# A change to a kernel

A Trainium2 kernel in Tile. Each change is traced through the code before it is run; then its result is given, and at the end why.

## The inputs

From the reference program:

~~~python
D_MODEL = 1024
BATCH = 1
SEQ = 1024
DEPTH = 2
DEC_BATCH = 8
DEC_SEQ = 1
PAST_LEN = 512
PAGE_SIZE = 128
N_MIXERS = 2
N_A_LAYERS = (DEPTH + 1) // 2
N_B_LAYERS = DEPTH // 2
CHUNK = 128
D_SGU = D_MODEL
SGU_GROUPS = 8
SGU_GROUP_DIM = D_SGU // SGU_GROUPS
N_HEADS = 8
HEAD_DIM = D_MODEL // N_HEADS
N_KV_HEADS = 2
KV_GROUP = N_HEADS // N_KV_HEADS
N_IDX_HEADS = 8
IDX_DIM = 64
TOPK_MAX = 256
Q_BLOCK = 128
Q_COLS = N_HEADS * HEAD_DIM
KV_COLS = N_KV_HEADS * HEAD_DIM
QI_COLS = N_IDX_HEADS * IDX_DIM
PROJ_B = Q_COLS + 2 * KV_COLS + QI_COLS + IDX_DIM + N_IDX_HEADS
D_FF = 2816
CONV_W = 3
ALPHA = (2 * DEPTH) ** 0.25
BETA = (8 * DEPTH) ** -0.25
LN_EPS = 1e-5
N_MOD = 6
kernel_name = 'hybrid_sgu_dsa_convglu_step'
~~~

The reference program's inputs, by name, type and shape:

~~~text
x_prompt: float32 [1, 1024, 1024]
x_sample: float32 [8, 1, 1024]
cache_k: float32 [1, 40, 128, 2, 128]
cache_v: float32 [1, 40, 128, 2, 128]
cache_kidx: float32 [1, 40, 128, 64]
state_conv: float32 [2, 8, 2, 2816]
page_table: int32 [8, 4]
c_prompt: float32 [1, 1024]
c_sample: float32 [8, 1024]
w_ada: float32 [2, 1024, 6144]
b_ada: float32 [2, 6144]
ln_g: float32 [2, 2, 1024]
ln_b: float32 [2, 2, 1024]
sgu_w_in: float32 [1, 1024, 2048]
sgu_b_in: float32 [1, 2048]
sgu_norm_g: float32 [1, 1024]
sgu_norm_b: float32 [1, 1024]
sgu_w_s: float32 [1, 8, 128, 128]
sgu_b_s: float32 [1, 8, 128]
sgu_w_out: float32 [1, 1024, 1024]
dsa_w_in: float32 [1, 1024, 2120]
dsa_w_out: float32 [1, 1024, 1024]
ffn_w_up: float32 [2, 1024, 5632]
ffn_conv_w: float32 [2, 3, 2816]
ffn_conv_b: float32 [2, 2816]
ffn_w_down: float32 [2, 2816, 1024]
~~~

## The kernel

This version passes the check below. Parts that the changes do not touch are left out, as marked.

~~~python
from collections import deque
from contextlib import ExitStack
import concourse.bass as bass
import concourse.tile as tile
from concourse import mybir
from concourse._compat import with_exitstack
F32 = mybir.dt.float32
F32R = mybir.dt.float32r
I32 = mybir.dt.int32
BF = mybir.dt.bfloat16
AF = mybir.ActivationFunctionType
OP = mybir.AluOpType
AX = mybir.AxisListType
D = 1024
KT = 8
NPT = 1024
NB = 8
T = NPT + NB
F = 2816
FT = 22
ALPHA = 4.0 ** 0.25
EPS = 1e-5
CH = [(0, 384), (384, 384), (768, 264)]
NEG = -1.0e30
BIG = 3.0e38
SCALE = 128 ** -0.5
KEEP_P = 256
KEEP_S = 128
NS = 513
SLOT = 1032
PUMP = (3, 4, 4)
PKV, PQ, PL = 7, 8, 2
PLAN = [("V1", "V", (2, 4)), ("A1", "A", (3, 5)), ("V2", "V", (7,)), ("A2", "A", (6, "s"))]
WV, WA = 2, 2
SPIN = [(1, 1), (3, 3), (2, 2), (1, 1)]
LAG = (3, 3, 3, 2, 2, 2, 2, 2)
U0 = 3
SAT = (6, 0)
QE = "GV"
KEEP = (3, 3)
# ... lines 41 to 46 stand in the diff
def hybrid_step(
    ctx: ExitStack, tc: tile.TileContext,
    x_prompt, x_sample, cache_k, cache_v, cache_kidx, state_conv, page_table, c_prompt, c_sample,
    w_ada, b_ada, ln_g, ln_b, sgu_w_in, sgu_b_in, sgu_norm_g, sgu_norm_b, sgu_w_s, sgu_b_s, sgu_w_out,
    dsa_w_in, dsa_w_out, ffn_w_up, ffn_conv_w, ffn_conv_b, ffn_w_down,
    y_prompt, y_sample, o_kp, o_vp, o_kip, o_ks, o_vs, o_kis, o_sgu, o_convp, o_convs,
):
    nc = tc.nc
    V, A, G, PE, SP = nc.vector, nc.scalar, nc.gpsimd, nc.tensor, nc.sync
    big = ctx.enter_context(tc.tile_pool(name="big", bufs=1))
    rpool = ctx.enter_context(tc.tile_pool(name="rp", bufs=1))
    tp = ctx.enter_context(tc.tile_pool(name="tp", bufs=1))
    wp = ctx.enter_context(tc.tile_pool(name="wp", bufs=4))
    raws = ctx.enter_context(tc.tile_pool(name="raws", bufs=3))
    sm = ctx.enter_context(tc.tile_pool(name="sm", bufs=1))
    dram = ctx.enter_context(tc.tile_pool(name="dram", bufs=1, space=bass.MemoryType.DRAM))
    psum = ctx.enter_context(tc.tile_pool(name="psum", bufs=4, space=bass.MemoryType.PSUM))
    BUFS = {"T": 13, "P": 2, "E": 2}
    def Tt(name, dt=F32, tag="T", n=SLOT):
# ... lines 66 to 73 stand in the diff
        mm(out, w[1], x[0], False, last)
    def mm3m(out, w, x, first, last):
        mm(out, w[0], x[0], first, False)
        mm(out, w[1], x[0], False, False)
        mm(out, w[0], x[1], False, last)
    def f(ap):
        return ap.bitcast(F32)
    def split(hi, lo, src, e_hi, e_lo):
        if e_hi == "A":
            A.activation(hi, src, AF.Copy)
        elif e_hi == "G":
            G.tensor_scalar(hi, src, 1.0, 0.0, op0=OP.mult, op1=OP.add)
        else:
            V.tensor_copy(hi, src)
        (V if e_lo == "V" else G).tensor_tensor(lo, src, f(hi), op=OP.subtract)
    def load_w(src, cols, pool=None, eng="GG"):
        n = KT * cols
        raw = raws.tile([128, SLOT], F32, name="raw", tag="raw")
        SP.dma_start(raw[:, :n].rearrange("p (k c) -> p k c", k=KT), src.rearrange("(k p) c -> p k c", p=128))
        if pool:
            hi, lo = Tt("whi", F32R, pool), Tt("wlo", F32R, pool)
        else:
            hi = wp.tile([128, SLOT], F32R, name="whi", tag="W")
            lo = wp.tile([128, SLOT], F32R, name="wlo", tag="W")
        split(hi[:, :n], lo[:, :n], raw[:, :n], eng[0], eng[1])
        return (hi[:, :n].rearrange("p (k c) -> p k c", k=KT), lo[:, :n].rearrange("p (k c) -> p k c", k=KT))
    def load_rows(src, pool=None, eng="GG"):
        raw = raws.tile([128, SLOT], F32, name="raw", tag="raw")
        SP.dma_start(raw[:, :1024], src)
        if pool:
            hi, lo = Tt("whi", F32R, pool[0]), Tt("wlo", F32R, pool[1])
        else:
            hi = wp.tile([128, SLOT], F32R, name="whi", tag="W")
            lo = wp.tile([128, SLOT], F32R, name="wlo", tag="W")
        split(hi[:, :1024], lo[:, :1024], raw[:, :1024], eng[0], eng[1])
        return hi, lo
    Hh = big.tile([128, KT, T], F32R, name="Hh")
    Hl = big.tile([128, KT, T], F32R, name="Hl")
    def load_half(src, j, eng):
        raw = raws.tile([128, SLOT], F32, name="raw", tag="raw")
        SP.dma_start(raw[:, :512].rearrange("p (k c) -> p k c", k=4),
                     src[512 * j:512 * j + 512, :].rearrange("(k p) c -> p k c", p=128))
        w = wp.tile([128, SLOT], F32R, name="wh", tag="W")
        split(w[:, 0:512], w[:, 512:1024], raw[:, :512], eng[0], eng[1])
        return [w[:, 512 * i:512 * i + 512].rearrange("p (k c) -> p k c", k=4) for i in range(2)]
    fq = deque()
    def pump(n=1):
        for _ in range(n):
            if fq:
                fq.popleft()()
    def drain():
        while fq:
            fq.popleft()()
    def dense(w, cols, c, tag="A"):
        c0, n = CH[c]
        b = bank(tag)
        for k in range(KT):
            mm3(b[:cols, :n], (w[0][:, k, :cols], w[1][:, k, :cols]), (Hh[:, k, c0:c0 + n], Hl[:, k, c0:c0 + n]),
                k == 0, k == KT - 1)
        return b
    def dense_half(w, j, c, b):
# ... lines 135 to 144 left out
    G.affine_select(out=ident, in_=ident, pattern=[[-1, 128]], compare_op=OP.is_equal, fill=0.0, base=0,
                    channel_multiplier=1)
    mhalf = sm.tile([128, 1], F32, name="mhalf")
    V.memset(mhalf, -0.5)
    def tr(out, in_):
        PE.transpose(out, in_, ident[:in_.shape[0], :in_.shape[0]])
# ... lines 151 to 168 left out
    for src in rows:
        starts.append(NPAR)
        NPAR += src.shape[0]
# ... lines 172 to 174 left out
    def load_params():
        r = 0
        for src in rows:
            n, s = src.shape[0], 0
            while s < n:
                m = min(n - s, 128 - r % 128)
                i = r // 128
                A.dma_start(PROW[r % 128:r % 128 + m, i * 128:(i + 1) * 128], src[s:s + m, :])
# ... lines 183 to 190 left out
    def ada_round(L, r, mk):
        st = {}
        def step(k):
            if k == 0:
                st["b"] = bank("B")
            rw = [mk(), mk()]
            for half in range(2):
                SP.dma_start(rw[half][:, :1024],
                             w_ada[L, k * 128:(k + 1) * 128, 2048 * r + 1024 * half:2048 * r + 1024 * half + 1024])
            for g in range(4):
                PE.matmul(st["b"][32 * g:32 * g + 32, :512], SCT[:, k, :], rw[g // 2][:, (g % 2) * 512:(g % 2 + 1) * 512],
                          start=(k == 0), stop=(k == KT - 1), skip_group_check=True)
        def fin():
            S = mk()
            A.activation(S[:, :512], st["b"], AF.Copy)
            b2 = bank("B")
            for j in range(4):
                tr(b2[:, j * 128:(j + 1) * 128], S[:, j * 128:(j + 1) * 128])
            bb = PAR[:, pBADA + L * 48 + 16 * r:pBADA + L * 48 + 16 * r + 16].rearrange("p (g j) -> p g j", j=4)
            mo = MOD[L][:, 16 * r:16 * r + 16, :].rearrange("p (g j) c -> p g j c", j=4)
            src = b2.rearrange("p (j g c) -> p g j c", j=4, g=4)
            for g in range(4):
                V.tensor_tensor(mo[:, g], src[:, g, :, 0:9], bb[:, g].unsqueeze(2).to_broadcast([128, 4, 9]), op=OP.add)
        out = [lambda k=k: step(k) for k in range(KT)]
        out.append(fin)
        return out
    def rawmk():
        return raws.tile([128, SLOT], F32, name="raw", tag="raw")
# ... lines 219 to 222 left out
    def fetch_x(c):
        for j in blocks_of(c):
            XT[j] = rawmk() if c == 0 else Tt("xt")
# ... lines 226 to 236 left out
    def half_load(k, hh):
        w = Tt("adaw", tag="P" if k in (2, 5) else "T")
# ... lines 239 to 241 left out
    def half_step(k, w, b):
        for g in range(4):
            PE.matmul(b[32 * g:32 * g + 32, :256], SCT[:, k, :], w[:, 256 * g:256 * g + 256], start=(k == 0), stop=(k == KT - 1),
                      skip_group_check=True)
    def half_end(hh, b):
        S = Tt("adas")
        A.activation(S[:, :256], b[:, :256], AF.Copy)
        b2 = bank("B")
        for j in range(2):
            tr(b2[:, j * 128:(j + 1) * 128], S[:, j * 128:(j + 1) * 128])
        bb = PAR[:, pBADA:pBADA + 16].rearrange("p (s h g j) -> p h j s g", s=2, h=2, g=2)[:, hh]
        mo = MOD[0][:, 0:16, :].rearrange("p (s h g j) c -> p h j s g c", s=2, h=2, g=2)[:, hh]
        src = b2[:, :256].rearrange("p (j s g c) -> p j s g c", j=2, s=2, g=2)
        for j in range(2):
            for i in range(2):
                V.tensor_tensor(mo[:, j, i], src[:, j, i, :, 0:9], bb[:, j, i].unsqueeze(2).to_broadcast([128, 2, 9]), op=OP.add)
# ... lines 258 to 299 left out
    def apply(c, k, b, af, R, lo="G"):
# ... lines 301 to 303 left out
        ht = sm.tile([128, 384], F32, name="ht", tag="ht", bufs=2)
# ... lines 305 to 310 left out
        (V if lo == "V" else G).tensor_tensor(Hl[:, k, c0:c0 + n], ht[:, :n], f(Hh[:, k, c0:c0 + n]), op=OP.subtract)
# ... lines 312 to 323 left out
    def norm_block(src, j, nt, tag="B"):
        n = ntok(j)
        bb = [bank(tag), bank(tag)]
        for k in range(KT):
            tr(bb[k // 4][:n, (k % 4) * 128:(k % 4 + 1) * 128], src(k))
# ... lines 329 to 334 left out
    def ln_steps(R, c, af, after=None, tag="B", tags="EP"):
        st = {}
        def t1(j):
            st[j] = rawmk() if j % 3 == 2 else Tt("n", tag=tags[j % 3])
# ... lines 339 to 345 left out
        if after:
            out.append(after)
# ... lines 348 to 360 left out
    aw.append([half_load(k, 1) for k in range(KT)])
# ... lines 362 to 382 left out
    def sgu_consts():
        ws = Tt("ws")
        SP.dma_start(ws[:, :1024].rearrange("p (g s) -> p g s", g=8), sgu_w_s[0].rearrange("g t s -> t g s"))
        G.affine_select(out=ws[:, :1024].rearrange("p (g s) -> p g s", g=8), in_=ws[:, :1024].rearrange("p (g s) -> p g s", g=8),
                        pattern=[[0, 8], [-1, 128]], compare_op=OP.is_ge, fill=0.0, base=0, channel_multiplier=1)
        for i in range(2):
            b = bank("B")
            for g in range(4):
                tr(b[:, g * 128:(g + 1) * 128], ws[:, (4 * i + g) * 128:(4 * i + g + 1) * 128])
# ... lines 392 to 406 left out
    PSC = [sm.tile([128, FT, NB], F32, name=f"PSC{l}") for l in range(2)]
    def conv_state(l):
        srow = Tt("srow")
        src = state_conv[l].rearrange("b j (f p) -> (b j f) p", p=128)
        SP.dma_start(srow[:, :256].rearrange("p (a c) -> p a c", c=128), src[0:256, :].rearrange("(a p) c -> p a c", p=128))
        SP.dma_start(srow[:96, 256:384], src[256:352, :])
# ... lines 413 to 419 left out
        def cw(j):
            return PAR[:, pCW + (l * 3 + j) * FT:pCW + (l * 3 + j + 1) * FT].unsqueeze(2).to_broadcast([128, FT, NB])
# ... lines 422 to 424 left out
        V.tensor_tensor(PSC[l], PSC[l], t2, op=OP.add)
        V.tensor_tensor(PSC[l], PSC[l], PAR[:, pCB + l * FT:pCB + (l + 1) * FT].unsqueeze(2).to_broadcast([128, FT, NB]),
# ... lines 427 to 463 left out
    fq.extend(ada_round(0, 1, lambda: Tt("adaw", tag="P")))
# ... lines 465 to 487 left out
    def vmix(j):
        if j == 8:
            g0, g1 = rawmk(), rawmk()
# ... lines 491 to 493 left out
            G.tensor_tensor(g0[:8, :D], g0[:8, :D], g1[:8, :D], op=OP.add)
            SP.dma_start(o_sgu[0, :, 0, :], g0[:8, :D])
        mix(j, NT[j])
    for j in range(9):
        if j < 8:
            fq.append(lambda j=j: vnorm(j) if j == 0 else None)
        fq.append(lambda j=j: (vnorm(j + 1) if j < 8 else None, vmix(j)))
    U = {}
    def product(m, c):
        c0, n = CH[c]
        V.tensor_tensor(VT[m][:, c0:c0 + n], VT[m][:, c0:c0 + n], U[m][:, c0:c0 + n], op=OP.mult)
    for i in range(8, 16):
        m = i - 8
        U[m] = Tt("U", tag="PPTT"[m % 4])
        for c in range(3):
            b = dense(pieces[i], 128, c)
            c0, n = CH[c]
            A.activation(U[m][:, c0:c0 + n], b[:, :n], AF.Gelu_apprx_tanh, bias=PAR[:, pSBI + m:pSBI + 1 + m])
            pump(2 if i < 12 else 1)
            if i > 11:
                product(m, c)
            if i == 15:
                for k in range(8):
                    split(Hh[:, k, c0:c0 + n], Hl[:, k, c0:c0 + n], VT[k][:, c0:c0 + n], "A", "V")
        if i == 11:
            drain()
            for c in range(3):
                for k in range(4):
                    product(k, c)
            fq.extend(ada_round(0, 2, rawmk))
        zload(i + 2)
    drain()
    for i in range(18, 24):
        zload(i)
    gate = gates(0, 2, "g02")
    t64 = {}
    def accumulate(R, dt, c, b, gate):
        gp, gs = gate
        c0, n = CH[c]
        npr = min(n, NPT - c0)
        V.scalar_tensor_tensor(R[c][:, dt, :npr], b[:, :npr], gp[:, dt:dt + 1], R[c][:, dt, :npr], op0=OP.mult, op1=OP.add)
        if n > npr:
            if dt == 0:
                t64[0] = sm.tile([128, KT, NB], F32, name="t64", tag="t64")
            V.tensor_tensor(t64[0][:, dt, :], b[:, npr:n], gs[:, dt, :], op=OP.mult)
            if dt == KT - 1:
                V.tensor_tensor(R[c][:, :, npr:n], R[c][:, :, npr:n], t64[0], op=OP.add)
    def out_proj(pcs, R, gate, af):
        for c in range(3):
            for dt in range(8):
                b = dense(pcs[dt], 128, c)
                accumulate(R, dt, c, b, gate)
                pump(2)
            fq.extend(ln_steps(R, c, af))
    af = affine(0, 3, 0)
    out_proj([pieces[16 + d] for d in range(8)], R, gate, af)
    def conv_glu(l, R, gate, tail_af, last, slow, prefetch=None):
        up = ffn_w_up[l]
        keep = KEEP[l]
        seven = l in SEVEN
        def last_t(ff):
            return ff < FT - 1 or keep == 3
# ... lines 556 to 562 stand in the diff
                return
            if s < 2:
                wl[ff, s] = load_w(up[:, s * F + ff * 128:s * F + (ff + 1) * 128], 128, pool="T" if ff == 1 else None)
            else:
                wl[ff, s] = load_rows(ffn_w_down[l, ff * 128:(ff + 1) * 128, :], pool=row_tags(ff), eng="AG" if seven and ff >= S0 else "GG")
        alast = sm.tile([128, 10, FT], F32, name="alast", tag="x2")
        gg = {}
        dq = deque()
        def down(grp, c, dt):
            c0, n = CH[c]
            b = bank("B")
            for i, ff in enumerate(grp):
                w = wl[ff, 2]
                mm3(b[:, :n], [x[:, dt * 128:(dt + 1) * 128] for x in w], [x[:, c0:c0 + n] for x in gg[ff]],
                    i == 0, i == len(grp) - 1)
            accumulate(R, dt, c, b, gate)
        def dpump(n):
            for _ in range(n):
                if dq:
                    dq.popleft()()
        tick = [0]
        def background():
            pump(2)
            tick[0] += 1
            if slow and not fq and tick[0] % 4 == 0:
                slow.popleft()()
        class Tile:
            pass
        tiles = {}
        def parts(ff):
            t = tiles[ff] = Tile()
            As, Cc = Tt("As", tag="E"), Tt("Cc", tag="P")
            gh, gl = Tt("gh", F32R), Tt("gl", F32R, "T" if last_t(ff) else "P")
            gg[ff] = (gh, gl)
            w0, w1, w2 = (PAR[:, pCW + (l * 3 + j) * FT + ff:pCW + (l * 3 + j) * FT + ff + 1] for j in range(3))
            cb = PAR[:, pCB + l * FT + ff:pCB + l * FT + ff + 1]
            def gate_part(c):
                c0, n = CH[c]
                npr = min(n, NPT - c0)
                b = dense(wl[ff, 0], 128, c)
                A.activation(As[:, c0:c0 + n], b[:, :n], AF.Copy)
                A.activation(Cc[:, c0:c0 + npr], b[:, :npr], AF.Identity, scale=w2, bias=cb)
                if n > npr:
                    V.scalar_tensor_tensor(Cc[:, NPT:T], b[:, npr:n], w2, PSC[l][:, ff, :], op0=OP.mult, op1=OP.add)
                for d, w in ((1, w1), (2, w0)):
                    a0 = max(c0, d)
                    V.scalar_tensor_tensor(Cc[:, a0:c0 + npr], As[:, a0 - d:c0 + npr - d], w, Cc[:, a0:c0 + npr],
                                           op0=OP.mult, op1=OP.add)
                A.activation(Cc[:, c0:c0 + n], Cc[:, c0:c0 + n], AF.Gelu_apprx_tanh)
            def up_part(c):
                c0, n = CH[c]
                b = dense(wl[ff, 1], 128, c)
                V.tensor_tensor(Cc[:, c0:c0 + n], b[:, :n], Cc[:, c0:c0 + n], op=OP.mult)
                split(gh[:, c0:c0 + n], gl[:, c0:c0 + n], Cc[:, c0:c0 + n], "A", "V")
            def finish():
                A.activation(alast[:, :, ff], As[:, 1022:1032], AF.Copy)
                if ff < FT - keep:
                    dq.extend(lambda c=c, dt=dt, ff=ff: down([ff], c, dt) for c in range(3) for dt in range(8))
            t.a, t.u, t.finish = gate_part, up_part, finish
        FB = {}
        def form(i, part, k):
            if (k, part) not in FB:
                FB[k, part] = Tt(f"F{k}{part}", F32R)
            return FB[k, part][:, i * TH:(i + 1) * TH]
        def form_steps():
            def X(i, j, k):
                return [f(x[:, 4 * i + k, j * TH:(j + 1) * TH]) for x in (Hh, Hl)]
            st = {}
            def sums(k):
                x11, x12, x21, x22 = (X(i, j, k) for i in range(2) for j in range(2))
                st[k] = rawmk()
                t1, t2, t4 = (st[k][:, i * TH:(i + 1) * TH] for i in range(3))
                V.tensor_tensor(t1, x12[0], x11[0], op=OP.subtract)
                V.tensor_tensor(t1, t1, x12[1], op=OP.add)
                V.tensor_tensor(t1, t1, x11[1], op=OP.subtract)
                V.tensor_tensor(t2, x22[0], t1, op=OP.subtract)
                V.tensor_tensor(t2, t2, x22[1], op=OP.add)
                G.tensor_tensor(t4, x21[0], t2, op=OP.subtract)
                G.tensor_tensor(t4, t4, x21[1], op=OP.add)
            def parts_of(k):
                form(0, 0, k), form(0, 1, k)
                split(FB[k, 0], FB[k, 1], st[k], "A", "V")
            def third(k):
                x12, x22 = X(0, 1, k), X(1, 1, k)
                d = sm.tile([128, 384], F32, name="d", tag="ht", bufs=2)[:, :TH]
                V.tensor_tensor(d, x22[0], x12[0], op=OP.subtract)
                V.tensor_tensor(d, d, x22[1], op=OP.add)
                V.tensor_tensor(d, d, x12[1], op=OP.subtract)
                split(Hh[:, k, TH:2 * TH], Hl[:, k, TH:2 * TH], d, "A", "V")
            return deque([lambda k=k, g=g: g(k) for k in range(4) for g in (sums, parts_of)] + [lambda k=k: third(k) for k in range(4)])
        raw_w, ops = {}, {}
        def wraw(ff, s):
            if ff < FT:
                t = raws.tile([128, SLOT], F32, name="raw", tag="raw")
# ... lines 657 to 694 stand in the diff
            u2 = sm.tile([128, 384], F32, name="u2", tag="ht", bufs=2)[:, :TH]
            w0, w1, w2 = (PAR[:, pCW + (l * 3 + j) * FT + ff:pCW + (l * 3 + j) * FT + ff + 1] for j in range(3))
            cb = PAR[:, pCB + l * FT + ff:pCB + l * FT + ff + 1]
            a, u, r = slice(0, TH), slice(TH, 2 * TH), slice(2 * TH, T)
            nr = NPT - 2 * TH
            def x(i, j):
                return [[H[:, 4 * i + k, j * TH:(j + 1) * TH] for k in range(4)] for H in (Hh, Hl)]
            def t(i):
                return [[form(i, part, k) for k in range(4)] for part in range(2)]
            def W(name):
                return ops[ff, name]
            def conv(c0, n, src, at):
                for d, w in ((1, w1), (2, w0)):
                    o = max(0, d - at)
                    V.scalar_tensor_tensor(Cc[:, c0 + o:c0 + n], src[:, at + o - d:at + n - d], w, Cc[:, c0 + o:c0 + n],
                                           op0=OP.mult, op1=OP.add)
# ... lines 711 to 755 stand in the diff
            conv(TH, TH, As, 2)
            gelu(u)
            V.scalar_tensor_tensor(Cc[:, 2 * TH:2 * TH + 1], As[:, TH + 1:TH + 2], w1, Cc[:, 2 * TH:2 * TH + 1], op0=OP.mult, op1=OP.add)
# ... lines 759 to 782 stand in the diff
            wload(*s)
        seq = [(ff, p) for ff in range(2) for p in ("a0", "a1", "u0", "u1")] + [(ff, p) for ff in range(2) for p in ("a2", "u2")] \
            + [(ff, p) for ff in range(2, S0 if seven else FT) for p in ("a0", "a1", "a2", "u0", "u1", "u2")]
        forms = form_steps() if seven else deque()
        for ff, p in seq:
            if ff not in tiles:
                parts(ff)
# ... lines 790 to 796 stand in the diff
                    forms.popleft()()
                    if len(forms) < 4:
                        forms.popleft()()
            n = ff + 2 if ff == 0 else ff + 1
            if p == "a2" and ff != 1:
                if seven and n >= S0:
                    wraw(n, 0)
                else:
                    wload(n, 0)
            if p == "u2":
                if ff != 1:
                    if seven and n >= S0:
                        wraw(n, 1)
                    else:
                        wload(n, 1)
                if not seven or ff + 1 < S0:
# ... lines 813 to 822 stand in the diff
            slow.popleft()()
        if prefetch:
            prefetch()
        for c in range(3):
            for dt in range(8):
                down(list(range(FT - keep, FT)), c, dt)
                pump(2)
            if tail_af:
                fq.extend(ln_steps(R, c, tail_af, (lambda c=c: last(c)) if last else None, "A", "TT" if seven else "EE"))
            else:
                last(c)
        al = alast.rearrange("p t f -> p (t f)")
        b = bank("B")
        tr(b[:110, 0:128], al[:, 0:110])
        tr(b[:110, 128:256], al[:, 110:220])
        ao = Tt("ao")
        V.tensor_copy(ao[:110, :256], b[:110, :256])
        SP.dma_start(o_convp[l, 0].rearrange("j (f p) -> (j f) p", p=128), ao[0:44, 0:128])
        for s in range(NB):
            t = s + 2
            SP.dma_start(o_convs[l, s, 1].rearrange("(f p) -> f p", p=128),
                         ao[(t % 5) * 22:(t % 5) * 22 + 22, (t // 5) * 128:(t // 5 + 1) * 128])
    gate = gates(0, 5, "g05")
    slow = deque(x for r in range(3) for x in ada_round(1, r, rawmk))
    xsp = [dram.tile([128, KT, CH[c][1]], F32, name=f"xsp{c}") for c in range(3)]
    af_box = {}
    spilled = []
    def spill(c):
        SP.dma_start(xsp[c], R[c])
        spilled.append(c)
    class Lazy:
        def __iter__(self):
            if "v" not in af_box:
                af_box["v"] = affine(1, 0, 1)
            return iter(af_box["v"])
    dwin = dsa_w_in[0]
    dcols = [(2048, 72)] + [(1536 + 128 * i, 128) for i in range(4)] + [(1024 + 128 * i, 128) for i in range(4)] \
        + [(128 * i, 128) for i in range(8)]
    pcs = {}
    def dload(i):
        if i < len(dcols):
            o, n = dcols[i]
            pcs[i] = load_w(dwin[:, o:o + n], n, [None, None, "T", "T", "P"][i] if i < 5 else None, eng=QE if i >= 9 else "GG")
    conv_glu(0, R, gate, Lazy(), spill, slow, lambda: (dload(0), dload(1)))
    misc = Tt("misc")
    at = [0]
    def carve(n, p=128):
        v = misc[:p, at[0]:at[0] + n]
        at[0] += n
        return v
    cmin, m01, bits, pows = carve(128), carve(256), carve(31).bitcast(I32), carve(31)
    onec, rmask, rep, ET, PN = carve(1), carve(8), carve(128, 8), carve(128, 8), carve(128, 8)
    WI, OS8, WM = carve(64), carve(64), carve(8)
    QSI = sm.tile([64, 8, 32], F32, name="QSI", tag="x1")
    WI = WI.rearrange("p (b c) -> p b c", b=8)
    OS8 = OS8.rearrange("p (b c) -> p b c", b=8)
    V.memset(cmin, BIG)
    G.affine_select(out=cmin, in_=cmin, pattern=[[-1, 128]], compare_op=OP.is_ge, fill=-BIG, base=0, channel_multiplier=1)
    V.memset(m01[:, 0:128], 0.0)
    V.tensor_scalar(m01[:, 128:256], cmin, 0.0, NEG, op0=OP.is_lt, op1=OP.mult)
    V.memset(onec, 1.0)
# ... lines 884 to 888 left out
    G.affine_select(out=rv, in_=rv, pattern=[[-32, 4], [-8, 2]], compare_op=OP.is_ge, fill=0.0, base=0, channel_multiplier=1)
    G.affine_select(out=rv, in_=rv, pattern=[[32, 4], [8, 2]], compare_op=OP.is_ge, fill=0.0, base=7, channel_multiplier=-1)
# ... lines 891 to 894 left out
        G.affine_select(out=rr[:, :, e, :], in_=rr[:, :, e, :], pattern=[[0, 4], [1, 8]], compare_op=OP.is_equal, fill=0.0, base=0,
                        channel_multiplier=-1)
# ... lines 897 to 899 left out
    junk = Tt("junk", BF, n=2 * SLOT)
# ... lines 901 to 907 left out
    V.tensor_scalar(pidx, pidx, 32.0, iop, op0=OP.mult, op1=OP.add)
# ... lines 909 to 911 left out
    def gather(dst, src, s):
        G.indirect_dma_start(out=dst, out_offset=None, in_=src,
# ... lines 914 to 916 left out
    def ki_part(c):
# ... lines 918 to 922 left out
        V.tensor_tensor(KIl[0:64, c0:c0 + npr], b[0:64, :npr], f(KIh[0:64, c0:c0 + npr]), op=OP.subtract)
# ... lines 924 to 927 left out
    def ki_rows(c):
        jj = [j for j in blocks_of(c) if j < 8]
        m = len(jj)
        KWt = rawmk()[:, :m * 72].rearrange("p (a c) -> p a c", c=72)
# ... lines 932 to 937 left out
        if c == 2:
# ... lines 939 to 941 left out
            kis = rawmk()[:8, :64]
# ... lines 943 to 947 left out
    def qi_part(t, c):
# ... lines 949 to 954 left out
        V.tensor_tensor(QI[c][64:128, h0, :npr], b[0:64, :npr], f(QI[c][0:64, h0, :npr]), op=OP.subtract)
        V.tensor_tensor(QI[c][0:64, h1, :npr], b[64:128, :npr], f(QI[c][64:128, h1, :npr]), op=OP.subtract)
# ... lines 957 to 961 left out
    def S(b):
        if b not in Spk:
            Spk[b] = Tt(f"S{b}"), 0
# ... lines 965 to 970 left out
    def idx_steps(b):
        def step(h, s, n):
            p = bank("A" if b < 6 else "B")
            q = QI[b // 3][:, h, (b % 3) * 128:(b % 3 + 1) * 128]
            mm(p[:, :n], q, KIh[:, s:s + n], True, False)
            mm(p[:, :n], q, KIl[:, s:s + n], False, True)
            rl = raws.tile([128, SLOT], F32, name="raw", tag="raw")
            A.activation(rl[:, :n], p[:, :n], AF.Relu, scale=0.125)
            if h == 0:
                V.tensor_scalar(S(b)[:, s:s + n], rl[:, :n], WI[:, b, h:h + 1], None, op0=OP.mult)
            else:
                V.scalar_tensor_tensor(S(b)[:, s:s + n], rl[:, :n], WI[:, b, h:h + 1], S(b)[:, s:s + n], op0=OP.mult, op1=OP.add)
        def diag():
            V.tensor_tensor(S(b)[:, b * 128:], S(b)[:, b * 128:], cmin, op=OP.min)
        return [lambda h=h, s=s, n=n: step(h, s, n) for h in range(8) for s, n in segs(128 * (b + 1))] + [diag]
    def search(name, items, eng):
# ... lines 987 to 992 left out
        if eng == "V":
            def counts(c):
                for i, (_, x, n, W, K) in enumerate(items):
                    V.tensor_scalar(junkV[:n, :W], x, c if c == 0.0 else f(c[:n, i:i + 1]), 0.0, op0=OP.is_ge, op1=OP.add,
# ... lines 997 to 1019 left out
        else:
            def counts(c, scale):
                for i, (_, x, n, W, K) in enumerate(items):
                    A.activation(junkA[:n, :W], x, AF.Sign, bias=c if c == 0.0 else f(c[:n, i:i + 1]),
# ... lines 1024 to 1028 left out
            G.tensor_tensor(acc, cnt, lim, op=OP.subtract)
# ... lines 1030 to 1037 left out
            for i in range(30, -1, -1):
# ... lines 1039 to 1041 left out
                G.tensor_tensor(acc, cnt, lim, op=OP.subtract)
# ... lines 1043 to 1045 left out
        for i, (key, x, n, W, K) in enumerate(items):
# ... lines 1047 to 1049 left out
            lock.append(1)
            cum = Tt("cum", tag="E")
            if eng == "A":
                yield V.tensor_scalar(cum[:n, :W], x, f(ti), 0.0, op0=OP.is_gt, op1=OP.add, accum_out=ci)
                V.tensor_scalar(bi, ci, K - 0.5, si, op0=OP.is_ge, op1=OP.mult)
                V.tensor_tensor(ti, ti, bi, op=OP.add)
            yield V.tensor_scalar(cum[:n, :W], x, f(ti), 0.0, op0=OP.is_gt, op1=OP.add, accum_out=ci)
            V.tensor_scalar(ai, ci, -1.0, float(K), op0=OP.mult, op1=OP.add)
            eq = Tt("eq", tag="E")
            yield V.tensor_scalar(eq[:n, :W], x, f(ti), None, op0=OP.is_equal)
            yield V.tensor_tensor_scan(cum[:n, :W], onec[:n].to_broadcast([n, W]), eq[:n, :W], 0.0, op0=OP.mult, op1=OP.add)
            yield V.scalar_tensor_tensor(eq[:n, :W], cum[:n, :W], ai, eq[:n, :W], op0=OP.is_gt, op1=OP.mult)
            yield V.scalar_tensor_tensor(x, x, f(ti), eq[:n, :W], op0=OP.is_lt, op1=OP.add)
# ... lines 1063 to 1076 left out
    def sample_scores():
# ... lines 1078 to 1082 left out
        def pair(ss):
# ... lines 1084 to 1093 left out
            for i, s in enumerate(ss):
                r0, e = 32 * (s // 2), s % 2
                PE.matmul(st["p"][r0:r0 + 32, :512], QSI[:, s, :], kt[0:64, i * 512:(i + 1) * 512], start=(e == 0), stop=(e == 1),
                          skip_group_check=True)
        def end():
            SS = Spk[3][0][:, 512:1026]
            rl = rawmk()
            A.activation(rl[:, :512], st["p"], AF.Relu, scale=0.125)
            pn = bank("B")
            for s in range(NB):
                r0, e = 32 * (s // 2), s % 2
                PE.matmul(pn[r0:r0 + 32, :8], QSI[:, s, :], kiT, start=(e == 0), stop=(e == 1), skip_group_check=True)
# ... lines 1106 to 1120 left out
    def starts(key):
        ready.add(key)
        for name, eng, keys in PLAN:
            if key in keys and ready.issuperset(keys):
                items = [(k, S(k), 128, 128 * (k + 1), KEEP_P) if k != "s" else (k, Spk[3][0][:8, 512:512 + NS], 8, NS, KEEP_S)
                         for k in keys]
                sq[eng].append(search(name, items, eng))
    for i in range(2, 5):
        dload(i)
    for c in range(3):
# ... lines 1131 to 1141 left out
        fq.append(lambda c=c: ki_rows(c))
        for b in blocks_of(c):
            if 2 <= b < 8:
                fq.extend(idx_steps(b))
                fq.append(lambda b=b: starts(b))
# ... lines 1147 to 1150 left out
    ksr, vsr = rawmk()[:8, :256], sm.tile([8, 256], F32, name="vsr", tag="x2")
    def kv_rows(kf, keep, srow, o_p, o_s):
        dst = []
        def go(i):
            if i % 2 == 0:
                dst.append(Tt("KO", tag="E") if keep is None else Tt("VO"))
                if keep is not None:
                    keep.append(dst[-1])
# ... lines 1159 to 1173 left out
    for w in range(2):
        kf = [Tt("kf0", tag="P"), Tt("kf1", tag="P")]
        for kvh in range(2):
            i = 5 + 2 * w + kvh
            if w == 0:
                kh, kl = Tt("kh", F32R), Tt("kl", F32R)
                KTs.append((kh, kl))
            for c in range(3):
# ... lines 1182 to 1184 left out
                if w == 0:
                    G.tensor_scalar(kh[:, c0:c0 + n], kf[kvh][:, c0:c0 + n], 1.0, 0.0, op0=OP.mult, op1=OP.add)
                    G.tensor_tensor(kl[:, c0:c0 + n], kf[kvh][:, c0:c0 + n], f(kh[:, c0:c0 + n]), op=OP.subtract)
# ... lines 1188 to 1212 left out
    def start_units(src, chunks, out, depth):
        seq = [(i, j) for i in range(8) for j in range(2)]
        wt, bk = {}, {}
        def load(n):
            if n < 16:
                i, j = seq[n]
                wt[n] = load_half(src[:, i * 128:(i + 1) * 128], j, QE)
# ... lines 1220 to 1233 left out
    def mask(b):
        return m01[:, 128:256] if b == 0 else (m01 if b == 1 else S(b))
    def qk_head(b, h):
        W = 128 * (b + 1)
        if h == 0:
            qh, ql = Tt("qh", F32R, "P"), Tt("ql", F32R, "P")
            qv = [x[:, :1024].rearrange("p (h t) -> p h t", h=8) for x in (qh, ql)]
            split(qv[0], qv[1], Q[b // 3][:, :, (b % 3) * 128:(b % 3 + 1) * 128], "G", "G")
# ... lines 1242 to 1244 left out
        if W <= 384 and h % 4 < 2:
            L = sm.tile([128, 384], F32, name="L", tag="ht", bufs=2)
        else:
            L = wp.tile([128, SLOT], F32, name="L", tag="W")
        Lt[b, h] = L
        mx = sm.tile([128, 4], F32, name="mx", tag="mx", bufs=8)
        sg = segs(W)
# ... lines 1252 to 1256 left out
        A.activation(L[:, :W], L[:, :W], AF.Exp, bias=mx[:, len(sg) - 1:len(sg)], scale=-1.0, accum_out=mx[:, 3:4])
        V.reciprocal(mx[:, 3:4], mx[:, 3:4])
        G.tensor_scalar(L[:, :W], L[:, :W], mx[:, 3:4], 0.0, op0=OP.mult, op1=OP.add)
    def pv_head(b, h):
# ... lines 1261 to 1264 left out
        for k0 in range(0, b + 1, 4):
# ... lines 1266 to 1269 left out
            ph = rawmk()
# ... lines 1271 to 1275 left out
        if i == 3:
# ... lines 1277 to 1279 left out
            V.tensor_tensor(dl, ov, f(dh), op=OP.subtract)
    def sample_attention():
# ... lines 1282 to 1303 left out
        def scores(ss):
            if "p" not in st:
                st["p"] = bank("A")
            for v in range(2):
                for s in ss:
                    r0, first = 32 * (s // 2), s % 2 == 0 and v == 0
                    PE.matmul(st["p"][r0:r0 + 32, :512], qsa[:, s, v, :], st["kt", s][:, v * 512:(v + 1) * 512], start=first, stop=False,
                              skip_group_check=True)
        def softmax():
# ... lines 1313 to 1315 left out
            for s in range(NB):
                for v in range(2):
                    r0, e = 32 * (s // 2), s % 2
                    PE.matmul(pn[r0:r0 + 32, :8], qsa[:, s, v, :], knT[:, v, :], start=(e == 0 and v == 0), stop=(e == 1 and v == 1),
                              skip_group_check=True)
            for j in range(4):
                PE.matmul(p[32 * j:32 * j + 32, :512], ET[:, 32 * j:32 * j + 32], SS[:8, :512], start=False, stop=True,
                          skip_group_check=True)
# ... lines 1324 to 1334 left out
        def transposed():
# ... lines 1336 to 1338 left out
            st["PT"] = KT2[0]
            A.activation(st["PT"][:, :512], b, AF.Copy)
# ... lines 1341 to 1344 left out
        def values(ss):
# ... lines 1346 to 1354 left out
            for r in range(4):
                for s in ss:
                    PE.matmul(od(s), st["PT"][:, r * 128 + 32 * (s // 2):r * 128 + 32 * (s // 2) + 32], kc[s][:, r * 256:(r + 1) * 256],
                              start=(r == 0), stop=False, skip_group_check=True)
            for s in ss:
                PE.matmul(od(s), PN[:, 32 * (s // 2):32 * (s // 2) + 32], vsr, start=False, stop=True, skip_group_check=True)
        def end():
# ... lines 1362 to 1366 left out
            for i in range(4):
                bh, v = divmod(i, 2)
                for e in range(2):
                    src = b[:, i * 128:(i + 1) * 128].rearrange("p (j r) -> p j r", j=4)[:, e::2, 8 * e + 4 * v:8 * e + 4 * v + 4]
                    V.tensor_copy(OS8[:, 4 * v:4 * v + 4, 4 * bh + e:4 * bh + e + 3:2], src.rearrange("p j g -> p g j"))
            split(Hh[:, :, NPT:T], Hl[:, :, NPT:T], OS8, "A", "V")
# ... lines 1373 to 1384 left out
    def start_out(c):
        start_units(dwo, (c,), lambda dt, c, b: accumulate(R1, dt, c, b, gate12), 1)
        units.append(lambda: fq.extend(ln_steps(R1, c, af13, tags="EE")))
    heads = [(b, h) for b in range(8) for h in range(8)]
    late = deque()
    for i, (b, h) in enumerate(heads):
# ... lines 1391 to 1399 left out
        late.append((b, h))
# ... lines 1401 to 1428 left out
    def final(c):
        if c == 0:
            for i, src in enumerate((ln_g, ln_b)):
                gbt[i] = raws.tile([128, SLOT], F32, name="raw", tag="raw")
                SP.dma_start(gbt[i][:, :D], bass.AP(tensor=src.tensor, offset=src.offset + 3 * D, ap=[[0, 128], [1, D]]))
# ... lines 1434 to 1445 left out
        for j in blocks_of(c):
            fq.append(lambda j=j: go(j))
# ... lines 1448 to 1454 left out
def kernel(**inputs):
# ... lines 1456 to 1461 left out
    for name in _INS:
        a = _np.ascontiguousarray(inputs[name])
        arrays[f"in_{name}_dram"] = a
        args.append(nc.dram_tensor(f"in_{name}_dram", a.shape, mybir.dt.from_np(a.dtype), kind="ExternalInput").ap())
    for i, shape in enumerate(_OUTS):
        args.append(nc.dram_tensor(f"out_{i}_dram", shape, F32, kind="ExternalOutput").ap())
# ... lines 1468 to 1471 left out
~~~

## The check

Each version is built for the chip and then run in the instruction-level simulator with its race detector on. The run must end, and the outputs must be finite and agree with the reference within bounds. A version can fail by a data race, a semaphore race, a deadlock, NaN or inf, wrong values, a read of memory that it has not written, or a refusal by the build. The simulator fills memory that was never written with NaN and refuses most reads of bytes that still belong to an earlier tile. Tile gives a tile its slot at its first write; tiles of one tag take their slots in the order in which the code first writes them, while other ready work may be reordered; a deadlock over slots is found when the kernel is built. The race detector takes semaphore waits and drains, with what follows from them, as order. Queue order serves between TensorE's matmuls and transposes, except in the row-tile case below; on another engine it does not order a compute instruction's write after an earlier compute instruction's read, whatever the distance. It also counts as data races, when nothing orders them, two engines on one PSUM bank and 32-partition quadrant, reads included; two matmuls from different row tiles of one tiling mode into one bank and quadrant; and two Pool instructions in which different Q7 cores both read or both write the same 16 partitions, the cores being counted from each operand's start partition. A wait on an engine's compute instruction covers its earlier compute instructions. Most reads of SBUF or PSUM bytes last written under another tensor's name are refused, padding included.

## Change 1, to the kernel above

~~~diff
--- before.py
+++ after.py
@@ -41,6 +41,7 @@
 SEVEN = (1,)
 TH = 344
 S0 = 4
+DP = (0, 2, 2, 2, 3, 3, 3, 3, 3, 3, 0)
 HY = 640
 TB = (1, 4, 7)
 @with_exitstack
@@ -66,8 +67,12 @@
         return tp.tile([128, n], dt, name=name, tag=tag, bufs=BUFS[tag])
     def bank(tag="A"):
         return psum.tile([128, 512], F32, name="ps" + tag, tag="ps" + tag)
+    pin = [False]
+    def pinned(i):
+        if pin[0]:
+            tc.keep_in_program_order(i)
     def mm(out, l, r, start, stop):
-        PE.matmul(out, l, r, start=start, stop=stop)
+        pinned(PE.matmul(out, l, r, start=start, stop=stop))
     def mm3(out, w, x, first, last):
         mm(out, w[0], x[0], first, False)
         mm(out, w[0], x[1], False, False)
@@ -556,7 +561,7 @@
         def row_tags(ff):
             if not seven:
                 return "TT" if last_t(ff) else None
-            return "TT" if ff < 2 else ("PE" if ff == 2 else ("PT" if ff < FT - 2 else None))
+            return "TT" if ff < 2 else ("PE" if ff == 2 else ("PT" if ff < FT - 2 else "TT"))
         wl = {}
         def wload(ff, s):
             if ff >= FT:
@@ -657,38 +662,34 @@
                 SP.dma_start(t[:, :1024].rearrange("p (k c) -> p k c", k=KT),
                              up[:, s * F + ff * 128:s * F + (ff + 1) * 128].rearrange("(k p) c -> p k c", p=128))
                 raw_w[ff, s] = [t[:, 0:512], t[:, 512:1024]]
-        def operand(ff, g):
+        def sums(ff, g):
             if ff >= FT:
                 return
             (a11, a12), (a21, a22) = raw_w[ff, 0], raw_w[ff, 1]
-            def slot(name):
-                t = wp.tile([128, SLOT], F32R, name="ws", tag="W")
-                hi, lo = t[:, 0:512], t[:, 512:1024]
-                ops[ff, name] = [x.rearrange("p (k c) -> p k c", k=4) for x in (hi, lo)]
-                return hi, lo
-            todo = []
-            if g in (0, 2, 4, 5):
-                name, src = {0: ("A11", a11), 2: ("A12", a12), 4: ("A21", a21), 5: ("A22", a22)}[g]
-                todo.append((*slot(name), src))
+            sf = Tt("sf", tag="P") if ff > S0 else rawmk()
+            x, y = sf[:, 0:512], sf[:, 512:1024]
+            if g == 1:
+                G.tensor_tensor(x, a21, a22, op=OP.add)
+                G.tensor_tensor(y, x, a11, op=OP.subtract)
             else:
-                sf = Tt("sf", tag="P") if ff > S0 else rawmk()
-                x, y = sf[:, 0:512], sf[:, 512:1024]
-                if g == 1:
-                    G.tensor_tensor(x, a21, a22, op=OP.add)
-                    G.tensor_tensor(y, x, a11, op=OP.subtract)
-                else:
-                    G.tensor_tensor(x, a11, a21, op=OP.subtract)
-                    G.tensor_tensor(y, a12, a22, op=OP.subtract)
-                    G.tensor_tensor(y, y, x, op=OP.add)
-                todo += [(*slot(f"S{g}"), x), (*slot(f"S{g + 1}"), y)]
-            for hi, lo, src in todo:
-                split(hi, lo, src, "A", "G")
+                G.tensor_tensor(x, a11, a21, op=OP.subtract)
+                G.tensor_tensor(y, a12, a22, op=OP.subtract)
+                G.tensor_tensor(y, y, x, op=OP.add)
+            raw_w[ff, f"S{g}"], raw_w[ff, f"S{g + 1}"] = x, y
+        def operand(ff, name):
+            if ff >= FT:
+                return
+            src = raw_w[ff, int(name[1]) - 1][int(name[2]) - 1] if name[0] == "A" else raw_w[ff, name]
+            t = wp.tile([128, SLOT], F32R, name="ws", tag="W")
+            hi, lo = t[:, 0:512], t[:, 512:1024]
+            ops[ff, name] = [x.rearrange("p (k c) -> p k c", k=4) for x in (hi, lo)]
+            split(hi, lo, src, "A", "G")
         def half_product(b, w, xs, first, last=True):
             for k in range(4):
                 x = [x[k] for x in xs]
                 for n, (i, j) in enumerate(((0, 0), (0, 1), (1, 0))):
-                    PE.matmul(b[:, :TH], w[i][:, k, :], x[j], start=first and k == 0 and n == 0, stop=last and k == 3 and n == 2,
-                              skip_group_check=True)
+                    pinned(PE.matmul(b[:, :TH], w[i][:, k, :], x[j], start=first and k == 0 and n == 0, stop=last and k == 3 and n == 2,
+                                     skip_group_check=True))
         def seven_tile(ff):
             Cc, X = Tt("Cc", tag="E"), Tt("X", tag="E")
             As, p5 = X[:, 0:TH + 2], X[:, TH + 2:2 * TH + 2]
@@ -711,45 +712,49 @@
             def gelu(s):
                 A.activation(Cc[:, s], Cc[:, s], AF.Gelu_apprx_tanh)
             def ends(s):
-                split(gg[ff][0][:, s], gg[ff][1][:, s], Cc[:, s], "A", "G")
+                split(gg[ff][0][:, s], gg[ff][1][:, s], Cc[:, s], "A", "V")
             def step(n):
-                dpump((0, 4, 4, 4, 4, 4, 4, 0)[n - 1])
+                dpump(n)
                 background()
             ba = bank("A")
             half_product(ba, W("A11"), x(0, 0), True)
             A.activation(u2, ba[:, :TH], AF.Copy)
+            step(DP[0])
             be = bank("A")
             half_product(be, W("A11"), x(0, 2), True)
-            step(1)
+            step(DP[1])
+            operand(ff, "S3")
             bb = bank("A")
             half_product(bb, W("S1"), t(0), True)
             A.activation(p5, bb[:, :TH], AF.Copy)
-            step(2)
-            operand(ff, 3)
+            step(DP[2])
+            operand(ff, "S4")
+            wraw(ff + 1, 0)
             bd = bank("A")
             half_product(bd, W("S2"), t(1), True)
             V.tensor_tensor(u2, bd[:, :TH], u2, op=OP.add)
-            step(3)
-            wraw(ff + 1, 0)
-            operand(ff, 4)
+            step(DP[3])
+            operand(ff, "A21")
             half_product(ba, W("A12"), x(1, 0), False)
             A.activation(Cc[:, a], ba[:, :TH], AF.Identity, scale=w2, bias=cb)
             V.tensor_copy(As[:, 0:2], ba[:, TH - 2:TH])
             conv(0, TH, ba, 0)
             gelu(a)
+            step(DP[4])
             half_product(be, W("A12"), x(1, 2), False)
             A.activation(Cc[:, 2 * TH:NPT], be[:, :nr], AF.Identity, scale=w2, bias=cb)
             V.scalar_tensor_tensor(Cc[:, NPT:T], be[:, nr:TH], w2, PSC[l][:, ff, :], op0=OP.mult, op1=OP.add)
             conv(2 * TH, nr, be, 0)
             A.activation(alast[:, :, ff], be[:, nr - 2:TH], AF.Copy)
-            step(4)
-            operand(ff, 5)
+            step(DP[5])
+            operand(ff, "A22")
             wraw(ff + 1, 1)
             bc = bank("A")
             half_product(bc, W("S3"), [[H[:, k, u] for k in range(4)] for H in (Hh, Hl)], True)
             V.tensor_tensor(p5, bc[:, :TH], p5, op=OP.add)
-            step(5)
-            operand(ff + 1, 0)
+            step(DP[6])
+            operand(ff + 1, "A11")
+            sums(ff + 1, 1)
             half_product(bb, W("S4"), x(1, 1), False)
             V.tensor_tensor(As[:, 2:TH + 2], bb[:, :TH], u2, op=OP.add)
             A.activation(Cc[:, u], As[:, 2:TH + 2], AF.Identity, scale=w2, bias=cb)
@@ -759,24 +764,28 @@
             V.scalar_tensor_tensor(Cc[:, 2 * TH:2 * TH + 2], As[:, TH:TH + 2], w0, Cc[:, 2 * TH:2 * TH + 2], op0=OP.mult, op1=OP.add)
             gelu(r)
             G.tensor_tensor(p5, p5, u2, op=OP.add)
-            step(6)
-            wload(ff, 2)
+            step(DP[7])
+            operand(ff + 1, "S1")
             bg = bank("A")
             half_product(bg, W("A21"), x(0, 2), True)
-            step(7)
-            operand(ff + 1, 1)
+            step(DP[8])
+            operand(ff + 1, "S2")
             half_product(bc, W("A22"), t(2), False)
             V.tensor_tensor(u2, bc[:, :TH], u2, op=OP.add)
-            half_product(bg, W("A22"), x(1, 2), False)
             gg[ff] = (Tt("gh", F32R), Tt("gl", F32R))
             V.tensor_tensor(Cc[:, u], p5, Cc[:, u], op=OP.mult)
             ends(u)
             V.tensor_tensor(Cc[:, a], u2, Cc[:, a], op=OP.mult)
             ends(a)
+            step(DP[9])
+            for i in ([ff] if ff < FT - 2 else (() if ff == FT - 2 else (ff - 1, ff))):
+                wload(i, 2)
+            half_product(bg, W("A22"), x(1, 2), False)
             V.tensor_tensor(Cc[:, r], bg[:, :TH], Cc[:, r], op=OP.mult)
             ends(r)
-            step(8)
-            operand(ff + 1, 2)
+            step(DP[10])
+            operand(ff + 1, "A12")
+            sums(ff + 1, 3)
             if ff < FT - keep:
                 dq.extend(lambda c=c, dt=dt, ff=ff: down([ff], c, dt) for c in range(3) for dt in range(8))
         for s in ((0, 0), (0, 1), (1, 0), (1, 1), (0, 2)):
@@ -790,7 +799,7 @@
             if (ff, p) == (0, "a2"):
                 drain()
             getattr(tiles[ff], p[0])(int(p[1]))
-            dpump(4)
+            dpump(6 if seven and ff == S0 - 1 else 4)
             background()
             if ff > 1 and forms:
                 if len(forms) > 4 or (ff, p[0]) == (S0 - 1, "u") and p != "u0":
@@ -813,10 +822,17 @@
                     wload(ff + 1, 2)
                 tiles[ff].finish()
         if seven:
-            for i in range(3):
-                operand(S0, i)
+            operand(S0, "A11")
+            sums(S0, 1)
+            operand(S0, "S1")
+            operand(S0, "S2")
+            operand(S0, "A12")
+            sums(S0, 3)
+            dpump(len(dq) - 24)
+            pin[0] = True
             for ff in range(S0, FT):
                 seven_tile(ff)
+            pin[0] = False
         dpump(100)
         drain()
         while slow:
~~~

### Trace

1. The hunks in order.
 - `DP` is added, one pump count per step of a tile.
 - `pinned` and `pin` wrap the matmuls in `mm` and `half_product`.
 - `row_tags` gives rows 20 and 21 tag T twice, where they had tag W.
 - `operand` is split into `sums` (tile `sf`: P, or raw for ff = 4) and `operand` by name (one W slot each).
 - `seven_tile` changes the order of operands, pumps, row loads and the second `bg` product. `ends` takes its low part on V.
 - The pump in tile 3 rises from 4 to 6.
 - The prologue makes four operands and both sums, pumps `len(dq) - 24`, and turns the pin on for tiles 4 to 21.

2. Names. `raw_w[ff, int(name[1]) - 1][int(name[2]) - 1]` gives for "A12" `raw_w[ff,0][1]` and for "A21" `raw_w[ff,1][0]`, the same halves as the old unpacking. `sums(ff,1)` stores S1 = a21+a22 and S2 = S1-a11; `sums(ff,3)` stores S3 = a11-a21 and S4 = a12-a22+S3. These are the removed formulas. The `sums` inside `form_steps` is local to it. For ff = 22 `wraw`, `sums` and `operand` return or do nothing.

3. Is each operand written before its product? The prologue makes A11, S1, S2 and A12 of tile 4. Within a tile S3 precedes `bc`, S4 the second `bb`, A21 the first `bg`, A22 the second `bc`. The tile's later half makes A11, S1, S2 and A12 of ff+1. All eight exist in time.

4. W slots, four in all, with matmuls held to program order. At tile start they hold A11, S1, S2, A12.
 - S3 needs A11's slot; both A11 products come before it.
 - S4 needs S1 (`bb` done), A21 needs S2 (`bd` done), A22 needs A12 (second `be` done).
 - A11' needs S3 (`bc` done), S1' needs S4 (second `bb` done), S2' needs A21 (first `bg` done).
 - A12' needs A22, whose last reader is the moved `half_product(bg, W("A22"), x(1, 2), False)`; `operand(ff + 1, "A12")` stands after it.

 Each release comes from an earlier matmul, so the pin makes no cycle here. The prologue's four wait only for tile 3's `wl`, read by dense products issued before the pin.

5. Raw slots, three. Prologue: raw(4,0), raw(4,1), `sf1`, then `sf2`. Does `sf2` have to take raw(4,0), which its own instruction reads? `sf1` is freed once S1 and S2 are split, and those need no product of tile 4 (W slots by step 4), so `sf2` takes that slot. In tile 4, `sf2` dies at S4 and raw(5,0) follows. raw(ff,1) dies at A22, just before `wraw(ff + 1, 1)`. A row load takes the third. In tile 21 no weight raws are left, so the two row raws fit.

6. Pump counts. `DP` sums to 0+2+2+2+3·6+0 = 24, all of it spent by `step(DP[9])`. One tile queues 3·8 = 24 downs. `dpump(len(dq) - 24)` leaves tile 3's 24, queued by `finish`. So tile ff pops exactly the downs of ff-1 before `wload(i, 2)`. Tiles 19 to 21 queue nothing because keep = 3; tile 20 pops an empty queue, which `if dq` allows.

7. P, two slots. At `sums(ff + 1, 1)`: whi(ff-1) is live and `sf2` of ff has died at S4. The new `sf1` takes that slot. At `wload`: the 24 downs have been issued, freeing whi(ff-1), and `sf1` has died at S2. `sf2` of ff+1 takes what remains. In tile 4 whi(3) holds one slot and Cc(3) has gone. In tile 20 whi(19) stays to the end: `sf1` of 21 uses the other, then `sf2` of 21 follows it. That fits.

8. T, thirteen slots, is the tight count, given that no unseen tile still holds one. Forms hold 8 (four k, two parts). In a middle tile, say ff = 10: gg(9) 2, wlo(9) 1, gg(10) 2 make 13. Then wlo(10) waits for downs(9), already ahead in PE order. Tile 19 ends with 8+2+1 = 11. Tile 20 adds gg(20): 13, with no row load. Tile 21 wants gg(21), two more. Is that a deadlock? The last reader of the forms is `half_product(bc, W("A22"), t(2), False)`, which stands before `gg[ff] = (...)`; no later tile reads them, so 8 slots come free. Then 5+2 and rows 20 and 21 at 2 each make 11. The suspicion fails on that order.

9. The tail has 2 T slots left. Part of `final` is left out. The final downs use banks B, and the pin is off by then. No cycle appears in the printed lines.

10. Banks A, four: ba, be, bb, bd; bc takes the one freed by `u2` or ba; bg comes after bb's read. At the next tile's start bg can still be held with ba, be and bb, and bd waits for V's `bg` read, whose product came earlier. Each open group owns its bank, and the Trainium skill on PSUM says a `first_mm` clears only its own bank × quadrants. So downs in B banks between the halves of `bg` clear nothing in it, and flags first/False are unchanged.

11. E, two slots: X(ff) replaces X(ff-1), whose last read is the product with `p5`; Cc(ff) replaces Cc(ff-1), last read by `ends(r)`. `u2` alternates over two `ht` slots. `ends` on V reads two SBUF operands, both from partition 0, so the skill's differing-quadrant hang does not arise. G's new sums touch only SBUF. The waits on `hi` and `sf` come from the tile tracking.

12. Row data: `[ff]` for ff < 20, nothing at 20, `(20, 21)` at 21, so `wl[19..21, 2]` all exist before the final downs. Downs for ff are queued after their row load.

13. `tc.keep_in_program_order(i)` takes the matmul's returned instruction. The Trainium skill does not describe this call; read as its name says, steps 4 to 10 show that every matmul's waits lead to earlier matmuls only. The riskiest new access is gg(21) with 13 T slots full, closed by the second `bc` product preceding it. What remains open is the unseen tail and that call; the forecast is a pass.

Verdict before the run: it passes the check (chance of passing: 80 in 100).

### Result

The version passed the check. It also gave the right result on a Trainium2 chip.

## Why change 1 passed

A near version deadlocked:

~~~text
DeadlockException: Deadlock detected!
Tile d_19137 (needed by I-19138, InstTensorTensor from kernel.py::653) is waiting for a slot of tag 'ht' of pool 'sm' (bufs=2); all of that tag's slots are held by d_19077, d_19083.
Tile Cc_18803 (needed by I-18832, InstActivation from kernel.py::609) is waiting for a slot of tag 'P' of pool 'tp' (bufs=2); all of that tag's slots are held by whi_18433, whi_18797.
Tile psA_19029 (needed by I-19030, InstMatmult from kernel.py::75) is waiting for a slot of tag 'psA' (without tag= or offset=, a tile's tag is its name) of pool 'psum' (bufs=4); all of that tag's slots are held by psA_18806, psA_18864, psA_18918, psA_18976.
[cut]
~~~

From that version to this one:

~~~diff
--- before.py
+++ after.py
@@ -800,5 +800,5 @@
                 drain()
             getattr(tiles[ff], p[0])(int(p[1]))
-            dpump(4)
+            dpump(6 if seven and ff == S0 - 1 else 4)
             background()
             if ff > 1 and forms:
@@ -829,4 +829,5 @@
             operand(S0, "A12")
             sums(S0, 3)
+            dpump(len(dq) - 24)
             pin[0] = True
             for ff in range(S0, FT):
~~~

The easiest place to break is the handover from unpinned tile 3 to the pinned tiles. `dpump(len(dq) - 24)` stands before `pin[0] = True`, so exactly tile 3's 24 downs are left and all of tile 2's are emitted unpinned.

By the printed loop, 40 downs are queued when tile 3 begins: 16 of tile 1 and 24 of tile 2. At 4 per step, six steps pop 24, leaving 16 of tile 2. At 6 they pop 36, leaving 4, which the new line pops.

The near version lacks both lines, so those 16 were emitted with the pin on, behind the first products of tile 4. Its message fits: `Cc_18803` waits for a P slot held by `whi_18433` and `whi_18797`. Only `parts` puts a `Cc` under P, and `row_tags` gives P only to rows from tile 2 on, so these are the `Cc` of tile 3 and the rows of tiles 2 and 3. Tile 2's row is released only by its last downs; these wait behind products that need an A bank; all four A banks are held by tile 3's dense results, numbered from `psA_18806` just after `Cc_18803`, which wait for `Cc`. The slots and their holders come from the code and the message; that `tc.keep_in_program_order` keeps the matmuls in program order is read from its name.

The trace in hindsight. The forecast was right. Step 6 came nearest: it found that `dpump(len(dq) - 24)` leaves tile 3's 24 and that `DP` sums to 24; both recount. It did not count the 40 queued downs or ask what tile 2's leftovers would do behind the pin. Step 7's "Cc(3) has gone" depends on that line without saying so. Step 13 instead named gg(21) as riskiest.

Step 9 rested on left-out lines, step 8 on no unseen tile holding a T slot, and step 13 on the call's name. The pass settles that the whole builds without a slot deadlock, and the chip run gave the right result.

To carry over. When matmuls are pinned to program order from some point on, count the deferred work still queued there. Any pinned item that alone releases a slot needed by earlier work must be emitted ahead of the pinned matmuls that wait for that work.
